# A change to a kernel

A Trainium2 kernel in Tile. Each change is traced through the code before it is run; then its result is given, and at the end why.

## The inputs

From the reference program:

~~~python
D_MODEL = 2048
BATCH = 1
SEQ = 256
DEPTH = 1
HEAD_DIM = 64
HEADS_PER_MIXER = 8
N_MIXERS = 4
MIX_WIDTH = N_MIXERS * HEADS_PER_MIXER * HEAD_DIM
D_FF = 4 * D_MODEL
QBLK = 128
EPS = 1e-6
NEG = -1e30
BIG = 1e30
N_BUCKETS = 32
MAX_EXACT = 16
MAX_DISTANCE = 4096
N_BIAS_HEADS = 3 * HEADS_PER_MIXER
NSA_KV_GROUPS = 2
NSA_Q_PER_GROUP = HEADS_PER_MIXER // NSA_KV_GROUPS
NSA_KV_WIDTH = NSA_KV_GROUPS * HEAD_DIM
NSA_CMP_LEN = 32
NSA_CMP_STRIDE = 16
NSA_CMP_HIDDEN = 256
NSA_SEL_LEN = 64
NSA_TOP_N = 16
NSA_WINDOW = 512
MOBA_BLOCK = 256
MOBA_TOPK = 3
LONGNET_PATTERNS = ((128, 1), (512, 4), (2048, 16))
GW = HEADS_PER_MIXER * HEAD_DIM
PROJ_SIZES = (
    GW, NSA_KV_WIDTH, NSA_KV_WIDTH, NSA_KV_WIDTH, NSA_KV_WIDTH, NSA_KV_WIDTH, NSA_KV_WIDTH, 3 * HEADS_PER_MIXER,
    GW, GW, GW,
    GW, GW, GW, HEADS_PER_MIXER,
    GW, GW, GW,
)
PROJ_WIDTH = 5920
GRID_W = 64
CTX_LEN = 256
HG_WIDTH = 1024
HY_WIDTH = D_MODEL - HG_WIDTH
HG_HEAD_DIM = 128
CHUNK = 64
def setup_inputs(seed=0):
    out = dict(first_inputs(seed))
    for name, value in second_inputs(seed + 1).items():
        if name != "x":
            out[name + "_2"] = value
    return out
def setup_inputs(seed=0):
    import zlib
    import numpy as np
    out = dict(_drawn_inputs(seed))
    spreads = {}
    factors = {'ctx_2': 8.0,
     'c_ctx_2': 8.0,
     'hgrn_lb_logits_2': 2.819,
     'hgrn_norm_g_2': 8.0,
     'hy_conv_b_2': 4.951,
     'flt_freq_2': 4.749,
     'norm2_g_2': 4.312}
    for name, (base, spread) in spreads.items():
        noise = np.random.default_rng([zlib.crc32(name.encode()), seed]).standard_normal(out[name].shape)
        drawn = base * np.exp(spread * noise) if base else spread * noise
        out[name] = __import__('jax').numpy.asarray(drawn.astype(out[name].dtype))
    for name, factor in factors.items():
        out[name] = (out[name] * factor).astype(out[name].dtype)
    return out
~~~

## The kernel

This version passes the check below. Parts that the changes do not touch are left out, as marked.

~~~python
import math
from contextlib import ExitStack
import numpy as np
import concourse.bass as bass
import concourse.tile as tile
from concourse import mybir
from concourse.masks import make_identity
F32 = mybir.dt.float32
F32R = mybir.dt.float32r
I32 = mybir.dt.int32
BF16 = mybir.dt.bfloat16
AF = mybir.ActivationFunctionType
# ... lines 13 to 15 left out
D = 2048
# ... lines 17 to 42 left out
    for tb in range(2):
# ... lines 44 to 69 left out
def layout(inputs):
# ... lines 71 to 79 left out
    flt = np.zeros((64, 2435), np.float32)
# ... lines 81 to 95 left out
class Account:
    def __init__(self):
        self.seen, self.last, self.rings, self.dma, self.part = {}, {}, {}, 0.0, 0.0
# ... lines 99 to 105 left out
    def after(self, eng, reads, writes):
        t = 0.0
        for ap, w in [(x, False) for x in reads] + [(x, True) for x in writes]:
            name, ks = self.keys(ap)
# ... lines 110 to 115 left out
    def note(self, eng, reads, writes, t):
        for ap, w in [(x, False) for x in reads] + [(x, True) for x in writes]:
            name, ks = self.keys(ap)
# ... lines 119 to 122 left out
class Meter:
    def __init__(self, eng, acc, cost, lag):
        self.eng, self.acc, self.cost, self.lag, self.t, self.table = eng, acc, cost, lag, 0.0, None
    def __getattr__(self, name):
# ... lines 127 to 129 left out
        def call(*a, **k):
            acc = self.acc
# ... lines 132 to 148 left out
class Ring:
    def __init__(self, pool, acc):
        self.pool, self.acc = pool, acc
    def tile(self, shape, dtype, tag=None, bufs=1, name=None):
        t = self.pool.tile(shape, dtype, tag=tag or name, bufs=bufs, name=name)
        ring = self.acc.rings.setdefault(tag or name, [])
        if len(ring) >= bufs:
            self.acc.last[t.tensor.name, "floor"] = self.acc.last.get(ring[-bufs], 0.0)
        ring.append(t.tensor.name)
        return t
# ... lines 159 to 162 left out
class Engines:
    def __init__(self, nc):
        self.nc = nc
        acc = self.acc = Account()
        self.tensor = Meter(nc.tensor, acc, pe_cost, 0.1)
        self.vector = Meter(nc.vector, acc, lambda name, a, k: (width(a[0]) + 65) / 960, 0.14)
        self.scalar = Meter(nc.scalar, acc, lambda name, a, k: (width(a[0]) + 290) / 1400, 0.2)
        self.gpsimd = Meter(nc.gpsimd, acc, lambda name, a, k: width(a[0]) / 420, 0.14)
        self.sync = Meter(nc.sync, acc, None, 0.1)
# ... lines 172 to 175 left out
    def __init__(self, src, nw, kind="mm", mm=None, ready=None, done=None):
        self.src, self.nw, self.kind, self.mm, self.ready, self.done = src, nw, kind, mm, ready, done
        self.wr = self.wh = self.wl = None
class Task:
    def __init__(self, gen, t):
        self.gen, self.over, self.kind, self.wait, self.need, self.t = gen, False, None, 0, {}, t
        self.advance()
    def advance(self):
        try:
            k = next(self.gen)
# ... lines 186 to 189 left out
            k = (k, 0, {})
        self.kind, self.wait, self.need = k
# ... lines 192 to 199 stand in the diff
        self.marks = {}
        self.avail = {"s": 2, "pt": 1, "o": 1, "big": 2, "acc": 4}
        for n in "XYR":
            for i in range(4):
                self.avail[n + str(i)] = 1
        self.avail.update(kv=4, aS=4, aP=3, K=1, Q=2)
        self.avail["B0"] = self.avail["B1"] = self.avail["A0"] = self.avail["E"] = 1
        self.ada_credit = 0.0
# ... lines 208 to 212 left out
    def spawn(self, gen, t=None):
        t = Task(gen, self.nc.acc.part if t is None else t)
        if not t.over:
            self.tasks.append(t)
        return t
    def queue(self, gens):
        self.lane.extend(gens)
    def has(self, need):
        return all(n() if k == "?" else self.avail[k] >= n for k, n in need.items())
    def take(self, **need):
        self.until(lambda: self.has(need))
        for k, n in need.items():
            self.avail[k] -= n
    def free(self, **res):
        for k, n in res.items():
            self.avail[k] += n
    def time(self, t):
        return max([t.t] + [self.free_at.get(b, 0.0) for k, n in t.need.items() if k in self.idle for b in self.idle[k][:n]])
    def pump(self, kind, passing=True):
# ... lines 232 to 234 left out
        for t in list(self.tasks):
# ... lines 236 to 257 left out
    def bank(self, kind, shape=(128, 512)):
# ... lines 259 to 262 left out
    def drop(self, t):
        kind, tag, _ = self.held.pop(id(t))
# ... lines 265 to 278 left out
    def until(self, cond):
        n = 0
        while not cond():
# ... lines 282 to 293 left out
            assert n < 500, "a task never ends"
    def mark(self, name):
        self.marks[name] = self.marks.get(name, 0) + 1
    def issue(self, u):
        u.wr = self.sb.tile([128, 2, 512], F32, tag="wr", bufs=5, name="wr")
        for dst, src in u.src(u.wr):
            self.nc.sync.dma_start(dst, src)
    def convert(self, u):
# ... lines 302 to 304 left out
        u.wh = self.sb.tile([128, 2, 512], F32R, tag="wh", bufs=3, name="wh")
        u.wl = self.sb.tile([128, 2, 512], F32R, tag="wl", bufs=3, name="wl")
# ... lines 307 to 309 left out
    def run(self, units):
        self.units.extend(units)
    def go(self):
        U = self.units
        nd = ncv = 0
        for i, u in enumerate(U):
            while nd < min(len(U), i + self.LA_DMA + 1):
# ... lines 317 to 320 left out
            while ncv < min(nd, i + min(i // 3, self.LA_CONV) + 1):
# ... lines 322 to 327 left out
            if u.done:
                u.done()
# ... lines 330 to 341 stand in the diff
            at, res = 0, []
            for c0, n in ranges:
                res.append((wr[:, :, at:at + n], w[k0:k0 + 256, c0:c0 + n].rearrange("(k p) n -> p k n", p=128)))
                at += n
            return res
        return src
    def group(self, w, k0, nk, ranges, mode, xh, xl, kt0, done, ready=None):
        nc = self.nc
        nw = sum(n for _, n in ranges)
        nu = nk // 256
        st = {}
        def make(j):
            def mm(u):
# ... lines 355 to 358 left out
                first, last = j == 0, j == nu - 1
                for k in range(2):
                    kt = kt0 + 2 * j + k
                    if mode == "F":
                        for n in range(nw // 128):
                            o = big[:, n * 256:n * 256 + 256]
                            c = slice(n * 128, n * 128 + 128)
                            for i, (a, b) in enumerate(((u.wh, xh()), (u.wh, xl()), (u.wl, xh()))):
                                nc.tensor.matmul(o, a[:, k, c], b[:, kt, :],
                                                 start=first and k == 0 and i == 0 and n % 2 == 0,
                                                 stop=last and k == 1 and i == 2, skip_group_check=True)
                    else:
                        for tb in range(2):
                            o = big[:, tb * 512:tb * 512 + nw]
                            s = slice(tb * 128, tb * 128 + 128)
                            for i, (a, b) in enumerate(((xh(), u.wh), (xh(), u.wl), (xl(), u.wh))):
                                nc.tensor.matmul(o, a[:, kt, s], b[:, k, :nw],
                                                 start=first and k == 0 and i == 0,
                                                 stop=last and k == 1 and i == 2, skip_group_check=True)
            return mm
        res = []
        for j in range(nu):
            last = j == nu - 1
# ... lines 382 to 396 left out
        for _ in range(3):
# ... lines 398 to 401 left out
    def transposed(self, src, r, tmp, gain, shift, hi, lo, mark):
# ... lines 403 to 410 left out
        for j in range(n + 1):
# ... lines 412 to 423 left out
            if j > 0:
                yield "V"
                jj, p = pend.pop(0)
                self.split(p.rearrange("p (k t) -> p k t", k=2), gain[:, 2 * jj:2 * jj + 2],
                           None if shift is None else shift[:, 2 * jj:2 * jj + 2],
                           hi[:, 2 * jj:2 * jj + 2], lo[:, 2 * jj:2 * jj + 2])
                self.drop(p)
                self.marks[mark] = 2 * jj + 2
    def split(self, p, gain, shift, hi, lo):
        nc = self.nc
        n, w = p.shape[1], p.shape[2]
        if shift is None:
            for k in range(n):
                g = gain[:, k:k + 1]
# ... lines 438 to 441 left out
        for k in range(n):
            nc.vector.tensor_scalar(t[:, k], p[:, k], gain[:, k:k + 1], shift[:, k:k + 1], OP.mult, OP.add)
        nc.scalar.activation(hi, t, AF.Copy)
        nc.vector.tensor_tensor(lo, t, hi.bitcast(F32), OP.subtract)
    def sq(self):
        return self.sm.tile([128, 512], F32, tag="sq", bufs=4, name="sq")
    def act_tiles(self, tag, name):
        return (self.sb.tile([128, NT, T], F32R, tag=tag + "h", name=name + "h"),
                self.sb.tile([128, NT, T], F32R, tag=tag + "l", name=name + "l"))
    def dump(self, name, ap):
        if self.dbg is not None and name in self.dbg:
            self.nc.scalar.dma_start(self.dbg[name], ap)
    def build(self):
        with ExitStack() as ctx:
            tc = self.tc
            self.sb = Ring(ctx.enter_context(tc.tile_pool(name="sb", bufs=1)), self.nc.acc)
            self.sm = Ring(ctx.enter_context(tc.tile_pool(name="sm", bufs=1)), self.nc.acc)
            self.ps = Ring(ctx.enter_context(tc.tile_pool(name="ps", bufs=1, space=PSUM)), self.nc.acc)
            ctx.enter_context(tc.manual_schedule())
# ... lines 461 to 470 stand in the diff
            self.go()
            assert not self.ada_left() and all(len(v) == n for v, n in
                                             ((self.idle["s"], 2), (self.idle["pt"], 1), (self.idle["o"], 1)))
    def setup(self):
        nc, sb, sm, A = self.nc, self.sb, self.sm, self.A
        self.X = sb.tile([128, 2, D], F32, tag="X", name="x")
        for c in range(0, D, 1024):
            for tb in range(2):
                nc.sync.dma_start(self.X[:, tb, c:c + 1024], A["x"][tb * 128:tb * 128 + 128, c:c + 1024])
        self.vec = sm.tile([128, sum(k for _, k in VECS)], F32, name="vec")
        nc.sync.dma_start(self.vec, A["p_vec"])
# ... lines 482 to 484 left out
        self.flt = sb.tile([128, 4096], F32, tag="R2l", name="flt")
# ... lines 486 to 491 left out
        ssq = sm.tile([128, 2], F32, tag="ssq", bufs=2, name="ssq")
        self.Y = sb.tile([128, 2, D], F32, tag="Y", name="scaled")
# ... lines 494 to 499 left out
        r = self.rsqrt(ssq, 1.0 / D)
        self.hT = self.act_tiles("R1", "hT")
        self.spawn(self.transposed(self.X, r, self.Y, self.kvec("g_mix_pre"), None, *self.hT, mark="hT"))
        self.spawn(self.prepare())
        nc.tensor.t = nc.acc.part
    def prepare(self):
        nc, sb, sm, A = self.nc, self.sb, self.sm, self.A
        yield ("V", 2, {})
        rel = self.tmp0[0:33, 384:1176]
        nc.sync.dma_start(rel, A["p_bias"])
        self.foxb = sm.tile([8, 1], F32, name="foxb")
# ... lines 511 to 519 stand in the diff
        nc.vector.tensor_scalar(self.silu, self.silu, 1.0, None, OP.add)
        nc.vector.reciprocal(self.silu, self.silu)
        nc.vector.tensor_tensor(self.silu, self.silu, cc, OP.mult)
# ... lines 523 to 529 left out
        nc.scalar.activation(lbt[:, 0:2], lbt[:, 0:2], AF.Exp)
        nc.vector.tensor_tensor(e1, e1, m, OP.add)
        nc.vector.reciprocal(e1, e1)
# ... lines 533 to 539 stand in the diff
        yield "V"
        bv = self.tmp0[0:16, 1176:1560]
        nc.vector.tensor_copy(bv, pb[0:16, 0:384])
# ... lines 543 to 553 left out
        self.mark("bias")
    def kvec(self, name):
        at = 0
        for n, k in VECS:
            if n == name:
                return self.vec[:, at:at + k]
            at += k
# ... lines 561 to 564 left out
    def mixer(self):
        A, sb = self.A, self.sb
        w = A["w_in"]
        xh, xl = (lambda: self.hT[0]), (lambda: self.hT[1])
        first = lambda j: self.marks.get("hT", 0) >= 2 * j + 2
        F = lambda rng, done, ready=None: self.group(w, 0, D, rng, "F", xh, xl, 0, done, ready)
        Tk = lambda rng, done: self.group(w, 0, D, rng, "T", xh, xl, 0, done)
        q4 = lambda: sb.tile([128, 4, 256], F32, tag="R3", bufs=4, name="r3")
        self.kv = {}
        def keep_f(key, scale, then=None):
            def done(big):
                yield ("V", 0, {"kv": 1})
                t = self.kv[key] = q4()
# ... lines 578 to 587 left out
        def keep_t(key, then=None):
            def done(big):
                yield ("V", 0, {"kv": 1})
                t = self.kv[key] = sb.tile([128, 2, 512], F32, tag="R3", bufs=4, name="r3")
# ... lines 592 to 606 left out
        U += F([(4384, 512)], keep_f("dq", -0.125)) + F([(4896, 512)], keep_f("dk", 1.0))
        U += Tk([(5408, 512)], keep_t("dv", lambda: self.start_full("d")))
# ... lines 609 to 614 stand in the diff
        wo = A["w_out"]
        oh, ol = (lambda: self.oT[0]), (lambda: self.oT[1])
        def part(n):
            def done(big):
                yield "V"
                if n == 0:
                    self.Y = sb.tile([128, 2, D], F32, tag="Y", name="mix")
# ... lines 622 to 629 left out
        def whole(n):
            def done(big):
                yield "V"
                if n == 0:
                    self.ssqp = self.sm.tile([128, 2, 4], F32, tag="ssqp", name="ssqp")
                    self.G = sb.tile([128, D], F32, tag="G", name="gain")
                    self.nc.scalar.dma_start(self.G, self.rowbc(self.A["g_mix_post"]))
                    self.X = sb.tile([128, 2, D], F32, tag="X", name="x")
                    for tb in range(2):
                        self.nc.scalar.dma_start(self.X[:, tb], self.A["x"][tb * 128:tb * 128 + 128, :])
                self.add_up(big, n)
                if n == 3:
                    self.spawn(self.after_mixer())
            return done
        U = []
        for n in range(4):
            U += self.group(wo, 0, 1536, [(n * 512, 512)], "T", oh, ol, 0, part(n),
                            lambda j: self.marks.get("oT", 0) >= 12)
        for n in range(4):
            U += self.group(wo, 1536, 512, [(n * 512, 512)], "T", oh, ol, 12, whole(n),
                            lambda j: self.marks.get("oT", 0) >= 16)
        self.run(U)
    def rowbc(self, ap):
        return bass.AP(tensor=ap.tensor, offset=ap.offset, ap=[[0, 128], [1, D]])
    def add_up(self, big, n, square=True, gain=True):
        nc = self.nc
        for tb in range(2):
# ... lines 657 to 687 left out
        self.h2T = self.act_tiles("R2", "h2T")
        yield from self.transposed(self.X, r, self.Y, self.kvec("g_mlp_pre"), None, *self.h2T, mark="h2T")
    def nsa_keys(self, big):
# ... lines 691 to 693 left out
        kv = self.nsakv = self.sb.tile([128, 2048], F32, tag="R3b", name="nsakv")
# ... lines 695 to 747 left out
    def compress(self, p):
# ... lines 749 to 758 left out
        hT = self.tmp0[:, 3928:4056].rearrange("p (a c) -> p a c", a=4)
# ... lines 760 to 782 left out
    def nsa_values(self, big):
# ... lines 784 to 790 left out
        self.gate = sm.tile([128, 2, 24], F32, name="gate")
        nc.scalar.activation(self.gate, z[:, :, 0:24], AF.Exp, scale=-1.0)
        yield "V"
        nc.vector.tensor_scalar(self.gate, self.gate, 1.0, None, OP.add)
        nc.vector.reciprocal(self.gate, self.gate)
        yield ("P", 0, {"pt": 1})
        p = self.bank("pt")
        for tb in range(2):
# ... lines 799 to 806 left out
        nc.scalar.activation(f[:, 1], f[:, 1], AF.Ln, bias=1.0)
# ... lines 808 to 814 left out
        self.mark("fox")
    def arena(self):
        a = self.ar = self.sb.tile([128, 4096], F32, tag="X", name="arena")
# ... lines 818 to 821 left out
        self.nc.scalar.dma_start(self.causal, self.A["c_causal"])
        self.cmpmask = a[:, 3584:3616].rearrange("p (t c) -> p t c", t=2)
        self.nc.scalar.dma_start(self.cmpmask, self.A["c_cmpmask"])
        self.nS = self.nP = self.nT = self.nO = self.nA = 0
        strip = self.sb.tile([128, 2, 8, 256], F32, tag="Y", name="strips")
        stripd = self.sb.tile([128, 8, 256], F32, tag="G", name="stripd")
        self.toeplitz(strip[:, 0], 0)
        self.toeplitz(strip[:, 1], 8)
        self.toeplitz(stripd, 16)
# ... lines 831 to 837 stand in the diff
            return True
        gens = [ready, self.nsa_cmp()]
# ... lines 840 to 842 left out
        self.queue(gens)
    def start_full(self, key):
        self.queue([self.attend(key, h, 0) for h in range(8)])
    def nsa_cmp(self):
        nc, sm = self.nc, self.sm
        yield ("P", 0, {"s": 2})
        q = self.kv["aq"]
        banks = [self.bank("s") for _ in range(2)]
# ... lines 851 to 870 left out
        nc.vector.tensor_tensor(m[:, 1], m[:, 0], self.gate[:, :, 0:8].rearrange("p t h -> p h t"), OP.mult)
        nc.vector.tensor_tensor(c, c, self.cmpmask[:, None].to_broadcast([128, 8, 2, 16]), OP.mult)
        nc.vector.tensor_tensor(c, c, m[:, 1, :, :, None].to_broadcast([128, 8, 2, 16]), OP.mult)
        self.mark("PC")
    def attend(self, key, h, w):
# ... lines 876 to 878 left out
        nsa, fox = key == "a", key == "c"
# ... lines 880 to 903 left out
        for tb, c0, n, u0 in ((0, 0, 128, 128), (1, 128, 256, 0)):
# ... lines 905 to 913 left out
        for tb, c0, n in ((0, 0, 128), (1, 128, 256)):
# ... lines 915 to 917 left out
        self.free(aS=1)
# ... lines 919 to 937 left out
        self.free(aP=1, kv=int(h == 7 and not nsa))
        o = self.po[pair][b:b + 64]
        last = not nsa or w == 1
        nc.tensor.matmul(o[:, 0:256], v(0), t[:, 0:256], start=w == 0, stop=False, skip_group_check=True)
        nc.tensor.matmul(o[:, 128:256], v(1), t[:, 256:384], start=False, stop=last and not nsa, skip_group_check=True)
        if nsa:
            nc.tensor.matmul(o[:, w * 128:w * 128 + 128], self.VC[0:nc_, h // 4], t[0:nc_, 384:512], start=False,
                             stop=last, skip_group_check=True)
        if last and b:
# ... lines 947 to 949 left out
            nc.scalar.activation(self.oT[0][:, kt], po[:, 0:256], AF.Copy)
            nc.vector.tensor_tensor(self.oT[1][:, kt], po[:, 0:256], self.oT[0][:, kt].bitcast(F32), OP.subtract)
            self.drop(po)
            self.mark("oT")
    def mlp(self, wu, wd, xt, mark, add):
        nc, sb = self.nc, self.sb
# ... lines 956 to 962 stand in the diff
                b = big.rearrange("p (a c) -> p a c", a=4)
                for i in range(2):
# ... lines 965 to 971 left out
                self.mark((mark, "up", g))
            return self.group(wu, 0, D, [(g * 512, 512)], "F", lambda: xt()[0], lambda: xt()[1], 0, done,
                              (lambda j: self.marks.get(mark, 0) >= 2 * j + 2) if g == 0 else None)
        def down(g):
            res = []
            for n in range(4):
                res += self.group(wd, g * 512, 512, [(n * 512, 512)], "T", lambda: st[g][0], lambda: st[g][1], 0,
                                  (lambda n: lambda big: add(big, n, g == 0, g == ng - 1))(n),
                                  lambda j: (mark, "up", g) in self.marks)
# ... lines 981 to 987 left out
        self.run(U)
    def mlp1(self):
        nc = self.nc
        def add(big, n, first, last):
            yield "V"
            if first and n == 0:
                self.Y = self.sb.tile([128, 2, D], F32, tag="Y", name="y")
                self.ssqp = self.sm.tile([128, 2, 4], F32, tag="ssqp", name="ssqp")
                self.G = self.sb.tile([128, D], F32, tag="G", name="gain")
                self.nc.scalar.dma_start(self.G, self.rowbc(self.A["g_mlp_post"]))
# ... lines 998 to 1001 left out
            else:
                self.add_up(big, n, last, last)
            if last and n == 3:
# ... lines 1005 to 1012 stand in the diff
        self.nc.scalar.dma_start(self.x2[:], self.X)
        self.uT = self.act_tiles("R2", "uT")
        yield from self.transposed(self.X, r, self.Y, self.gain1[:, 0], self.ada_k[:, 0, 0], *self.uT, mark="uT")
        self.mark("x2through")
    def plan_ada(self):
        nc, A = self.nc, self.A
# ... lines 1019 to 1022 left out
        self.grow = self.tc.dram_tile([2, D], F32, name="grow")
        w = A["w_ada_2"]
        st = {}
        loaded, halfway = [], []
        def context(g, ns, k, wr):
            if k == 0:
                st[g] = [self.sb.tile([128, 512], F32, tag="acc", bufs=4, name="acc") for _ in range(ns)]
            if ns == 2:
# ... lines 1031 to 1035 left out
        def latent(g, ns, k, wr):
            t, c = st[g][0], self.silu[:, k:k + 1]
            if k:
                nc.scalar.activation(wr, wr, AF.Copy, scale=c)
                nc.gpsimd.tensor_tensor(t, t, wr, OP.add)
            else:
# ... lines 1042 to 1070 stand in the diff
        bias = self.kvec("b_ada_2")[:, 4 * g:4 * g + 4]
        c4 = slice(4 * q, 4 * q + 4)
        for n, t in enumerate(acc):
# ... lines 1074 to 1078 left out
            self.free(acc=1)
# ... lines 1080 to 1082 left out
            nc.vector.tensor_tensor(dst, dst, bias, OP.add)
        part = ("shift, scale 1", "gate 1", "shift, scale 2", "gate 2")[(0, 0, 1, 2, 2, 3)[j]]
        self.mark(part)
        if self.marks[part] == 8 and j < 2:
# ... lines 1087 to 1089 left out
            self.mark("ada1")
        elif self.marks[part] == 8:
            nc.vector.scalar_tensor_tensor(self.gain2, self.ada_k[:, 3, 0], 1.0, self.kvec("norm2_g_2"), OP.add, OP.mult)
        elif j in (2, 5) and self.marks[part] == 4:
# ... lines 1094 to 1096 left out
            yield "V"
            b = self.sq()[0:16, 0:128]
# ... lines 1099 to 1107 stand in the diff
            nc.scalar.dma_start(c, self.A["ctx_2"][tb * 128:tb * 128 + 128, :])
            yield ("V", 2, {})
# ... lines 1110 to 1115 left out
            r = self.rsqrt(s, 1.0 / D, (128, 1), "cr")
# ... lines 1117 to 1127 left out
                           self.cT[0][:, k4, t128], self.cT[1][:, k4, t128])
                self.drop(p)
# ... lines 1130 to 1139 stand in the diff
        yield "V"
        for layer in range(2):
            nc.vector.tensor_scalar(h, p[0:64, 256:512], vt[:, 2 * layer:2 * layer + 1], vt[:, 1:2], OP.add, OP.mult)
            self.drop(p)
            nc.vector.tensor_scalar(n, h, 1.0 / (2.0 * math.pi), 12582912.0, OP.mult, OP.add)
            nc.vector.tensor_scalar(n, n, 12582912.0, None, OP.subtract)
            nc.vector.scalar_tensor_tensor(h, n, -6.28125, h, OP.mult, OP.add)
            nc.vector.scalar_tensor_tensor(h, n, -(2.0 * math.pi - 6.28125), h, OP.mult, OP.add)
            nc.vector.tensor_scalar(h, h, 3.1415925, -3.1415925, OP.min, OP.max)
            yield "V"
            nc.scalar.activation(h, h, AF.Sin)
            if layer == 0:
                yield ("P", 0, {"pt": 1})
# ... lines 1153 to 1159 stand in the diff
        for half in range(2):
# ... lines 1161 to 1167 stand in the diff
        kinds = (("s", "pt"), ("s", "o"))[half]
        need = {k: 1 for k in kinds}
        for tb in range(2):
# ... lines 1171 to 1178 stand in the diff
            nc.vector.tensor_tensor(g, b[1], win[:, 1, tb], OP.mult)
            for d in range(2):
# ... lines 1181 to 1194 left out
        for fb in range(2):
            yield ("P", 0, need)
            b = [self.bank(k) for k in kinds]
            for d in range(2):
                for tb in range(2):
                    nc.tensor.matmul(b[d], self.dft[:, d, tb, fb * 128:fb * 128 + 128], win[:, 1 - d, tb],
# ... lines 1201 to 1209 left out
        self.mark("filt")
        if self.marks["filt"] == 2:
# ... lines 1212 to 1221 left out
    def slot(self, name):
        if name[0] in "XY":
            if name[0] not in self.arenas:
                self.arenas[name[0]] = self.sb.tile([128, 4, 4, 256], F32, tag=name[0], name="ar" + name[0])
            return self.arenas[name[0]][:, int(name[1])]
        if name[0] == "R":
            if "R" not in self.arenas:
                self.arenas["R"] = [self.sb.tile([128, 4, 256], F32, tag="R3", bufs=4, name="arR") for _ in range(4)]
            return self.arenas["R"][int(name[1])]
        if name[0] == "B":
            if "B" not in self.arenas:
                self.arenas["B"] = self.sb.tile([128, 2, 4, 256], F32, tag="G", name="arB")
# ... lines 1234 to 1244 stand in the diff
                t = self.cv[half] = (self.slot(name).rearrange("p a b -> p (a b)").rearrange("p (a b) -> p a b", a=2) if half
                                     else self.states[:, :, 4:8].rearrange("p d h e -> p d (h e)"))
# ... lines 1247 to 1261 stand in the diff
            hh = half * 4 + h
            nc.vector.tensor_scalar(z[:, h], z[:, h], self.lb1[:, d, hh:hh + 1], self.lb[:, d, hh:hh + 1], OP.mult, OP.add)
# ... lines 1264 to 1271 stand in the diff
            for h in range(2):
                r = f[:, h, ::-1] if d == 0 else f[:, h]
# ... lines 1274 to 1291 left out
            for h in range(2):
                c = (2 * pr + h) * 128
# ... lines 1294 to 1296 left out
                                     skip_group_check=True)
            yield "V"
# ... lines 1299 to 1306 stand in the diff
    def block2(self):
        A, nc = self.A, self.nc
        w = A["w_in_2"]
        xh, xl = (lambda: self.uT[0]), (lambda: self.uT[1])
        ready = lambda j: self.marks.get("uT", 0) >= 2 * j + 2
        self.p2 = {}
        names = {(0, "zf"): "X0", (0, "zb"): "X1", (0, "v"): "Y0", (0, "q"): "Y1", (0, "g"): "Y2",
                 (1, "zf"): "R0", (1, "zb"): "R1", (1, "v"): "Y3", (1, "q"): "X0", (1, "g"): "X1",
                 (0, "hv"): "X2", (0, "h1"): "X3", (0, "h0"): "Y0", (1, "hv"): "R0", (1, "h1"): "R1", (1, "h0"): "R2"}
        extra = {(0, "zf"): "X2", (0, "zb"): "X3", (1, "zf"): "R2", (1, "zb"): "R3"}
        U = []
        def hgrn(half, kind):
            col = {"q": 0, "zf": 1024, "zb": 2048, "v": 3072, "g": 4096}[kind] + 512 * half
# ... lines 1320 to 1322 left out
            def done(big):
# ... lines 1324 to 1326 left out
                need["?"] = lambda: "x2through" in self.marks
                yield ("V", 0, need)
                t = self.p2[half, kind] = self.slot(name)
                if kind in ("zf", "zb"):
                    self.sigmoid_to(big, t, perm)
                    k = self.p2[half, "k" + kind[1]] = self.slot(extra[half, kind])
                    self.queue([self.gates(half, int(kind == "zb"), t, k)])
                elif kind == "g":
# ... lines 1335 to 1338 left out
                    self.queue([self.head(half, h) for h in range(4)])
# ... lines 1340 to 1368 left out
        for half in range(2):
            for kind in ("zf", "zb", "v", "q", "g"):
                U += hgrn(half, kind)
        for half in range(2):
# ... lines 1373 to 1386 left out
        def whole(n):
            def done(big):
                yield "V"
                if n == 0:
                    self.ssqp = self.sm.tile([128, 2, 4], F32, tag="ssqp", name="ssqp")
                    self.G = self.sb.tile([128, D], F32, tag="G", name="gain")
# ... lines 1393 to 1410 left out
        for tb in range(2):
# ... lines 1412 to 1414 left out
        for tb in range(2):
# ... lines 1416 to 1427 left out
        self.u2T = self.act_tiles("R2", "u2T")
# ... lines 1429 to 1450 left out
    def hgrn_room(self):
# ... lines 1452 to 1455 left out
        a = self.arenas["A"] = [self.sb.tile([128, 512], F32, tag="ad", bufs=6, name="arA") for _ in range(6)]
        acc = lambda n: self.sb.tile([128, 512], F32, tag="acc", bufs=4, name=n)
# ... lines 1458 to 1469 left out
    def head(self, half, h):
# ... lines 1471 to 1496 left out
        if half:
# ... lines 1498 to 1502 left out
            vt = room["vt"]
# ... lines 1504 to 1523 left out
        self.free(E=1)
# ... lines 1525 to 1543 left out
        self.free(K=1)
# ... lines 1545 to 1560 left out
        self.free(Q=1)
# ... lines 1562 to 1569 left out
        for tb in range(2):
# ... lines 1571 to 1576 left out
        for tb in range(2):
# ... lines 1578 to 1583 left out
            self.mixT = self.act_tiles("R1", "mixT")
# ... lines 1585 to 1593 left out
    def hyena(self, half):
# ... lines 1595 to 1610 left out
        for pr in range(2):
# ... lines 1612 to 1620 left out
        for fb in range(2):
            yield ("P", 0, {"s": 2})
            b = [self.bank("s") for _ in range(2)]
# ... lines 1624 to 1627 left out
            t = [self.sq() for _ in range(3)]
# ... lines 1629 to 1637 left out
        for pr in range(2):
            yield ("P", 0, {"o": 1})
            p = self.bank("o")
            for i in range(2):
                c = (2 * pr + i) * 128
# ... lines 1643 to 1647 left out
            for i in range(2):
                ct = half * 4 + 2 * pr + i
                uu, y = u[:, 2 * pr + i], self.sq()[:, 0:256]
                nc.vector.tensor_scalar(uu, uu, self.kvec("hy_bias_2")[:, ct:ct + 1], None, OP.mult)
                nc.vector.scalar_tensor_tensor(y, p[:, i * 256:i * 256 + 256], self.hyr[:, ct:ct + 1], uu, OP.mult, OP.add)
                nc.vector.tensor_tensor(y, y, x0[:, 2 * pr + i], OP.mult)
                self.keep_split(y, 8 + ct)
                self.mark("mixT")
            self.drop(p)
        if half == 0:
            self.free(X2=1, X3=1, Y0=1, Y1=1, Y2=1)
# ... lines 1659 to 1670 stand in the diff
                nc.scalar.activation(self.Y[:, 0, n * 512:n * 512 + 512], big[:, 0:512], AF.Copy)
                nc.vector.tensor_copy(self.Y[:, 1, n * 512:n * 512 + 512], big[:, 512:1024])
                self.drop(big)
            elif last:
# ... lines 1675 to 1680 left out
            if last and n == 3:
                r = self.norm_of()
                for c0 in range(0, D, 1024):
                    for tb in range(2):
                        x = self.X[:, tb, c0:c0 + 1024]
# ... lines 1686 to 1689 left out
                        nc.sync.dma_start(self.out[tb * 128:tb * 128 + 128, c0:c0 + 1024], x)
        self.mlp(self.A["w_mlp1_2"], self.A["w_mlp2_2"], lambda: self.u2T, "u2T", add)
def kernel(**inputs):
# ... lines 1693 to 1696 left out
    A = {n: nc.dram_tensor(f"in_{n}_dram", a.shape, mybir.dt.from_np(a.dtype), kind="ExternalInput").ap()
         for n, a in arrays.items()}
    out = nc.dram_tensor("out_0_dram", (T, D), F32, kind="ExternalOutput").ap()
    with tile.TileContext(nc) as tc:
        Builder(nc, tc, A, out, None).build()
    r = run_bass_kernel_spmd(nc, [{f"in_{n}_dram": a for n, a in arrays.items()}], core_ids=[0])
    return np.asarray(r.results[0]["out_0_dram"]).reshape(1, T, D)
~~~

## The check

Each version is built for the chip and then run in the instruction-level simulator with its race detector on. The run must end, and the outputs must be finite and agree with the reference within bounds. A version can fail by a data race, a semaphore race, a deadlock, NaN or inf, wrong values, a read of memory that it has not written, or a refusal by the build. The simulator fills memory that was never written with NaN and refuses most reads of bytes that still belong to an earlier tile. Tile gives a tile its slot at its first write; tiles of one tag take their slots in the order in which the code first writes them, while other ready work may be reordered; a deadlock over slots is found when the kernel is built.

## Change 1, to the kernel above

~~~diff
--- before.py
+++ after.py
@@ -192,8 +192,8 @@
 class Builder:
     LA_DMA, LA_CONV = 4, 2
     AHEAD = 99
-    RATE = 1.6, 1.0
-    CAP, LAG = 3.0, 99.0
+    RATE = 0.8, 1.0, 0.4
+    CAP, EARLY = 3.0, 1.5
     def __init__(self, nc, tc, A, out, dbg):
         self.nc, self.tc, self.A, self.out, self.dbg = Engines(nc), tc, A, out, dbg
         self.units, self.tasks, self.lane = [], [], []
@@ -330,12 +330,9 @@
             self.pump("P")
         self.until(lambda: not self.tasks and not self.lane)
     def ada(self):
-        if self.marks.get("hT", 0) < 16:
-            return
-        self.ada_credit = min(self.CAP, self.ada_credit + (self.RATE[0] if self.ada_left() > 256 else self.RATE[1]))
-        nc = self.nc
-        while (self.ada_credit >= 1 and self.ada_left() and max(nc.vector.t, nc.scalar.t) < nc.tensor.t + self.LAG and
-               self.ada_step()):
+        rate = self.RATE["u2T" in self.marks and 2 or "h2T" in self.marks and 1 or 0]
+        self.ada_credit = min(self.CAP, self.ada_credit + rate)
+        while self.ada_credit >= 1 and self.ada_left() and self.ada_step():
             self.ada_credit -= 1
     def cols(self, w, k0, ranges):
         def src(wr):
@@ -461,10 +458,8 @@
             self.setup()
             self.plan_ada()
             self.mixer()
-            for half, kind in ((0, "v"), (0, "zf")):
-                self.run(self.ctx_group(half, kind))
             self.mlp1()
-            for half, kind in ((0, "zb"), (1, "v"), (1, "zf"), (1, "zb")):
+            for half, kind in ((0, "v"), (0, "zf"), (0, "zb"), (1, "v"), (1, "zf"), (1, "zb")):
                 self.run(self.ctx_group(half, kind))
             self.block2()
             self.mlp2()
@@ -511,9 +506,6 @@
         nc.sync.dma_start(self.foxb, A["p_fox"])
         self.phi_w2 = self.flt[:, 3072:3328].rearrange("p (a k d) -> p a k d", a=2, k=2)
         nc.sync.dma_start(self.phi_w2, A["p_phi"])
-        nc.sync.dma_start(self.flt[0:64, 0:2435], A["p_flt"])
-        self.dft = sb.tile([128, 2, 2, 256], F32, tag="G", name="dft")
-        nc.sync.dma_start(self.dft, A["c_dft"])
         cc = self.vec[:, 64:96]
         self.silu = sm.tile([128, 32], F32, name="silu")
         nc.scalar.activation(self.silu, cc, AF.Exp, scale=-1.0)
@@ -533,7 +525,6 @@
         nc.vector.tensor_tensor(self.lb, m, e1, OP.mult)
         nc.vector.tensor_scalar(self.lb1, self.lb, -1.0, 1.0, OP.mult, OP.add)
         self.mark("silu")
-        self.spawn(self.filters())
         yield ("P", 0, {"s": 1})
         pb = self.bank("s")
         nc.tensor.matmul(pb[0:16, 0:384], rel[:, 0:16], rel[:, 24:408], start=True, stop=True)
@@ -609,6 +600,7 @@
         last = U[-1].done
         def through():
             last()
+            self.spawn(self.filters())
             self.spawn(self.context())
         U[-1].done = through
         self.run(U)
@@ -831,7 +823,7 @@
         self.strip, self.stripd = strip[:, :, :, ::-1], stripd[:, :, ::-1]
     def start_nsa(self):
         def ready():
-            if not all(n in self.marks for n in ("cmp", "fox", "bias")) or self.marks.get("filt") != 2:
+            if not all(n in self.marks for n in ("cmp", "fox", "bias")):
                 return False
             self.arena()
             self.oT = self.act_tiles("R2", "oT")
@@ -956,7 +948,7 @@
         st = {}
         def up(g):
             def done(big):
-                yield ("V", 0, {"?": lambda: self.marks.get(("ctx", 0))})
+                yield "V"
                 h = sb.tile([128, 4, 256], F32R, tag="R3", bufs=4, name="uph")
                 l = sb.tile([128, 4, 256], F32R, tag="R3", bufs=4, name="upl")
                 st[g] = (h, l)
@@ -1005,8 +997,7 @@
                 self.spawn(self.after_mlp1())
         self.mlp(self.A["w_up"], self.A["w_down"], lambda: self.h2T, "h2T", add)
     def after_mlp1(self):
-        yield "V"
-        assert not self.ada_left()
+        yield ("V", 0, {"?": lambda: not self.ada_left(1)})
         r = self.residual(self.X)
         self.dump("x2", self.X)
         self.x2 = self.tc.dram_tile([128, 2, D], F32, name="x2")
@@ -1042,29 +1033,32 @@
                 nc.scalar.activation(t, wr, AF.Copy, scale=c)
             if k == 15:
                 self.spawn(self.ada_sum(g, st.pop(g)), nc.gpsimd.t)
-        todo = [(g, 2 if g < 8 else 1, k) for g in list(range(0, 8)) + list(range(12, 20)) + list(range(8, 12)) +
-                list(range(20, 24)) for k in range(16)]
+        todo = [[(g, 2 if g < 8 else 1, k) for g in gs for k in range(16)]
+                for gs in (range(12, 16), (*range(0, 8), *range(16, 20), *range(8, 12)), range(20, 24))]
+        starts = ("hT", "h2T", "u2T")
         def step():
             moved = False
             if halfway:
                 latent(*halfway.pop(0))
-                moved = True
             if loaded:
                 g, ns, k, wr, at = loaded[0]
-                if at <= nc.tensor.t and (k or self.avail["acc"] >= ns):
+                if at <= nc.tensor.t + self.EARLY and (k or self.avail["acc"] >= ns):
                     if k == 0:
                         self.avail["acc"] -= ns
                     context(g, ns, k, wr)
                     halfway.append(loaded.pop(0)[:4])
                     moved = True
-            if todo and len(loaded) < 4:
-                g, ns, k = todo.pop(0)
+                    if ns == 1:
+                        latent(*halfway.pop(0))
+            i = next((i for i in range(3) if todo[i]), 0)
+            while todo[i] and self.marks.get(starts[i], 0) >= 16 and len(loaded) < 4:
+                g, ns, k = todo[i].pop(0)
                 wr = self.sb.tile([128, 512], F32, tag="ad", bufs=6, name="ad")
                 nc.sync.dma_start(wr, w[k * 128:k * 128 + 128, g * 512:g * 512 + 512])
                 loaded.append((g, ns, k, wr, nc.acc.dma + 2.0))
-                moved = True
             return moved
-        self.ada_step, self.ada_left = step, lambda: len(todo) + len(loaded) + len(halfway)
+        self.ada_step = step
+        self.ada_left = lambda i=2: sum(len(t) for t in todo[:i + 1]) + len(loaded) + len(halfway)
     def ada_sum(self, g, acc):
         nc = self.nc
         j, q = divmod(g, 4)
@@ -1099,9 +1093,13 @@
             nc.vector.tensor_copy(b, p[0:16, 0:128])
             self.drop(p)
             nc.gpsimd.dma_start(self.grow[j // 3].rearrange("(k p) -> k p", p=128), b)
+            if j == 5:
+                self.G = self.sb.tile([128, D], F32, tag="G", name="gain")
+                nc.scalar.dma_start(self.G, self.rowbc(self.grow[1]))
+                self.mark("gate 2 row")
     def context(self):
         nc, sm = self.nc, self.sm
-        yield ("V", 0, {"?": lambda: "ada1" in self.marks and self.marks.get("oT", 0) >= 12})
+        yield ("V", 0, {"?": lambda: "ada1" in self.marks and self.marks.get("filt") == 2})
         self.cT = self.act_tiles("R1", "cT")
         for tb in range(2):
             c = self.sb.tile([128, D], F32, tag="R3b", name="ctx")
@@ -1130,10 +1128,17 @@
         self.mark("cT")
     def filters(self):
         nc, sm = self.nc, self.sm
-        ar = self.flt
-        w3 = ar[0:64, 0:2048]
-        zT, w1, w2, vt = ar[0:33, 2048:2304], ar[0:33, 2304:2368], ar[0:64, 2368:2432], ar[0:64, 2432:2435]
-        h, n = ar[0:64, 2436:2692], ar[0:64, 2692:2948]
+        yield ("V", 0, {"?": lambda: self.marks.get("oT", 0) >= 12 and not self.ada_left(0)})
+        tiles = [self.sb.tile([128, 512], F32, tag="ad", bufs=6, name="flt") for _ in range(6)]
+        w3 = [t[0:64] for t in tiles[0:4]]
+        small, hn = tiles[4][0:64, 0:387], tiles[5][0:64]
+        zT, w1, w2, vt = small[0:33, 0:256], small[0:33, 256:320], small[:, 320:384], small[:, 384:387]
+        h, n = hn[:, 0:256], hn[:, 256:512]
+        nc.sync.dma_start(small, self.A["p_flt"][:, 2048:2435])
+        for i in range(4):
+            nc.sync.dma_start(w3[i], self.A["p_flt"][:, i * 512:i * 512 + 512])
+        self.dft = self.sb.tile([128, 2, 2, 256], F32, tag="R3b", name="dft")
+        nc.sync.dma_start(self.dft, self.A["c_dft"])
         yield ("P", 0, {"pt": 1})
         p = self.bank("pt")
         nc.tensor.matmul(p[0:64, 256:512], w1, zT, start=True, stop=True, skip_group_check=True)
@@ -1153,7 +1158,6 @@
                 p = self.bank("pt")
                 nc.tensor.matmul(p[0:64, 256:512], w2, h, start=True, stop=True)
                 yield "V"
-        yield ("V", 0, {"?": lambda: self.marks.get("hT", 0) >= 16})
         self.hyss = sm.tile([128, 8], F32, name="hyss")
         self.hyr = sm.tile([128, 8], F32, name="hyr")
         self.spec = self.tc.dram_tile([2, 2, 128, 2, 512], F32, name="spec")
@@ -1161,7 +1165,7 @@
             self.spawn(self.spectrum(half, h, w3))
     def spectrum(self, half, h, w3):
         nc, A = self.nc, self.A
-        place = self.sb.tile([128, 8, 512], F32, tag="XY"[half], name="spectrum")
+        place = self.sb.tile([128, 8, 512], F32, tag=("R1h", "R1l")[half], name="spectrum")
         win, kk = [place[:, 4 * i:4 * i + 4].rearrange("p (d t) c -> p d t c", d=2) for i in range(2)]
         for d in range(2):
             nc.sync.dma_start(win[:, d], A["c_win"][d, :, half * 512:half * 512 + 512].rearrange("(t p) c -> p t c", p=128))
@@ -1171,8 +1175,7 @@
             yield ("P", 0, need)
             b = [self.bank(k) for k in kinds]
             for d in range(2):
-                c0 = d * 1024 + half * 512
-                nc.tensor.matmul(b[d], h[:, tb * 128:tb * 128 + 128], w3[:, c0:c0 + 512], start=True, stop=True)
+                nc.tensor.matmul(b[d], h[:, tb * 128:tb * 128 + 128], w3[2 * d + half], start=True, stop=True)
             yield "V"
             f, g = win[:, 0, tb], self.sq()
             nc.vector.tensor_tensor(f, b[0], f, OP.mult)
@@ -1234,11 +1237,10 @@
             return self.arenas["B"][:, int(name[1])]
         raise KeyError(name)
     def ctx_group(self, half, kind):
-        name = {(0, "zb"): "R0", (1, "v"): "B0", (1, "zf"): "R1", (1, "zb"): "B1"}.get((half, kind))
+        name = {(0, "zf"): "R0", (0, "zb"): "R1", (1, "v"): "B0", (1, "zf"): "R2", (1, "zb"): "R3"}.get((half, kind))
         col = {"zf": 1024, "zb": 2048, "v": 3072}[kind] + 512 * half
-        row = lambda n: self.sb.tile([128, 4, 256], F32, tag="R3", bufs=4, name=n)
         def done(big):
-            yield ("V", 0, {name: 1} if name else {"?": lambda: self.avail["kv"] == 4})
+            yield ("V", 0, {name: 1} if name else {})
             if self.states is None:
                 self.states = self.sb.tile([128, 2, 8, 128], F32, tag="R3b", name="states")
             if kind == "v":
@@ -1247,15 +1249,14 @@
                 self.nc.scalar.activation(t[:, 0], big[:, 0:512], AF.Copy)
                 self.nc.vector.tensor_copy(t[:, 1], big[:, 512:1024])
             else:
-                t = self.slot(name) if name else row("ctxz")
+                t = self.slot(name)
                 self.sigmoid_to(big, t, False)
-                k = None if name else row("ctxk")
-                self.queue([self.ctx_state(half, int(kind == "zb"), name, t, k)])
+                self.queue([self.ctx_state(half, int(kind == "zb"), name, t)])
             self.drop(big)
         return self.group(self.A["w_in_2"], 0, D, [(col, 512)], "T" if kind == "v" else "F",
                           lambda: self.cT[0], lambda: self.cT[1], 0, done,
                           (lambda j: "cT" in self.marks) if (half, kind) == (0, "v") else None)
-    def ctx_state(self, half, d, name, z, ks):
+    def ctx_state(self, half, d, name, z):
         nc, sm = self.nc, self.sm
         yield ("V", 0, {"?": lambda: not half or self.marks.get(("ctx", 0)) == 2})
         for h in range(4):
@@ -1264,8 +1265,7 @@
         for pr in range(2):
             yield "V"
             f = z[:, 2 * pr:2 * pr + 2]
-            k = (ks[:, 2 * pr:2 * pr + 2] if ks is not None else
-                 self.sb.tile([128, 512], F32, tag="acc", bufs=4, name="ctxk").rearrange("p (h t) -> p h t", h=2))
+            k = self.sb.tile([128, 512], F32, tag="acc", bufs=4, name="ctxk").rearrange("p (h t) -> p h t", h=2)
             nc.vector.tensor_scalar(k, f, -1.0, 1.0, OP.mult, OP.add)
             nc.scalar.activation(f, f, AF.Ln)
             yield "V"
@@ -1299,8 +1299,7 @@
             h0 = half * 4 + 2 * pr
             nc.vector.tensor_copy(self.states[:, d, h0:h0 + 2], p[:, 0:256].rearrange("p (h e) -> p h e", h=2))
             self.drop(p)
-        if name:
-            self.free(**{name: 1})
+        self.free(**{name: 1})
         self.mark(("ctx", half))
         if half and self.marks[("ctx", half)] == 2:
             self.free(B0=1)
@@ -1659,12 +1658,10 @@
     def mlp2(self):
         nc = self.nc
         def add(big, n, first, last):
-            yield "V"
+            yield ("V", 0, {"?": lambda: not last or "gate 2 row" in self.marks})
             if first and n == 0:
                 self.Y = self.sb.tile([128, 2, D], F32, tag="Y", name="y2")
                 self.ssqp = self.sm.tile([128, 2, 4], F32, tag="ssqp", name="ssqp")
-                self.G = self.sb.tile([128, D], F32, tag="G", name="gain")
-                nc.scalar.dma_start(self.G, self.rowbc(self.grow[1]))
                 self.G2 = self.sb.tile([128, D], F32, tag="R3b", name="gain")
                 nc.scalar.dma_start(self.G2, self.rowbc(self.A["final_norm_g_2"]))
             if first:
~~~

### Trace

1. The hunks, in diff order.
- Class constants: `RATE` gets three entries, `EARLY` replaces `LAG`.
- `ada`: the rate is picked by mark; the `hT` gate and the clock gate go.
- `build`: all six `ctx_group`s now follow `mlp1`.
- `prepare`: the DMAs of `p_flt` (into tag R2l) and `c_dft` (into tag G) go, as does `spawn(self.filters())`.
- `mixer`: `through` spawns `filters`.
- `start_nsa`: the `filt` wait goes.
- `mlp`: `up` no longer waits for `("ctx", 0)`.
- `after_mlp1`: an assert becomes a wait on `ada_left(1)`.
- `plan_ada`: three stages.
- `ada_sum`: allocates G and marks "gate 2 row".
- `context`: waits for `filt`.
- `filters`: six tiles of tag `ad`, `dft` in R3b.
- `spectrum`: `place` in R1h/R1l, `w3` is a list.
- `ctx_group`, `ctx_state`: slots R0 to R3 and B0, `k` always from `acc`.
- `mlp2`: waits for the row and no longer loads G.

2. Does the new `p_flt` layout hold the same numbers? `small` takes columns 2048:2435, which is 387 wide: zT 0:256, w1 256:320, w2 320:384, vt 384:387. Old offsets minus 2048 give 0, 256, 320 and 384. `w3[i]` holds columns i*512 onward; the old `c0 = d * 1024 + half * 512` is block 2d+half, and the new index is `w3[2 * d + half]`. For d=1, half=1 that is block 3, column 1536. All 64 rows of the host array `np.zeros((64, 2435))` are loaded. `h` and `n` are 256 columns each of one 512-wide tile, and `h` is written by VectorE before Sin reads it. The values match, and the matmul operands stay in SBUF.

3. Can the six `ad` tiles collide with the ada stream? `filters` waits on `not self.ada_left(0)`, which sums `todo[0]`, `loaded` and `halfway`. At zero, every ad tile of groups 12 to 15 has had its reads emitted. `step` then selects i=1, whose load needs `h2T` >= 16. The opposite order matters too: a stage-1 ad load on the sync queue before the spectra have emitted their `w3` matmuls would block later weight loads, and could deadlock. `h2T` is made only after `whole(3)`, which needs oT 16 and 32 units of w_out, while `filters` opens at oT 12. Each spectrum has two tb and two fb rounds, all with atomic bank needs. No printed wait orders `filt` before `h2T`; the gap is wide, but the `pump` lines are left out. This stays a small risk.

4. Does stage 0 finish in time? It has 4 groups times 16, so 64 items at 0.8 per unit. The projections are more than 90 units (5920 columns, 8 units per group) and w_out adds 32, so about 100 credits or more. The first call only loads and returns False, leaving the credit. Each ns=1 item runs `context`, then `latent` in the same step, and `halfway` holds one entry at most. `silu` must be emitted first: `prepare` writes it early, while loads wait for `hT` 16, near the end of `transposed`. The count closes.

5. Tags R1h and R1l: hT, spectrum, cT, mixT. `filters` is spawned in `through`, after the last w_in unit's matmuls, so hT's reads are emitted. `place` is 8*512*4 = 16384 bytes, equal to 16*256*4 of an act tile. `context` now needs `filt` == 2 before cT. The lines after that mark are left out.

6. Tag R3b: nsakv, dft, ctx, states, G2. oT >= 12 was already the gate of `context`, which wrote this tag. Is that enough for nsakv? It needs the NSA heads among the first twelve pairs; the lane is queued in order with "d" last, as `start_full("d")` follows the last projection. dft is 4 KiB in an 8 KiB tag. Its last reads shown are in `spectrum`, before `filt`. A later reader through `self.dft` in `hyena` would be in left-out lines; the earlier dft also lost its G slot to `stripd`, so a reload there is implied.

7. Was the removed `filt` wait of `start_nsa` still guarding something? It kept `arena` (X), strips (Y), `stripd` (G) and oT (R2) off the filter tiles. None of those tags is used by filters now. `phi_w2` in R2l is read under `compress`, covered by "cmp"; tmp0's bias part is covered by "bias". X and Y of `transposed` end with `hT` 16, which every projection's later units require. It closes.

8. Stage 1 has 16 groups, 256 items, at 1.0 per unit. mlp1 has 16*(8+8) = 256 units; the stage opens near unit 7, so it ends a few units into the context groups. Is there a cycle? `after_mlp1` waits for `ada_left(1)`; stage 2 cannot refill `loaded`, since it needs `u2T`. `context` needs ada1, from groups 0 to 7, the first 128 items, so cT is due mid-mlp1. The first ctx unit waits on "cT" only. No cycle.

9. `ctx_state` takes `acc` tiles without reserving `avail`. At that time the ada stream is on groups 8 to 11 with ns=1. The first `ctx_state` follows ctx unit 16, when stage 1 should have drained. Even late, one or two accumulators leave two of four slots. A deadlock would need all four held.

10. `up` drops its wait: tag R3 gets uph/upl after attention, because w_out needed oT 16, and the old ctxz/ctxk rows are gone. `slot("R0")` allocates four R3 tiles in a ctx `done`, after every `down` unit has been issued. R0 to R3 are taken and freed by name, so block2's R0 (`zf` of half 1) waits. `states[:, :, 4:8]` holds v until `("ctx", 0)` == 2, which half 1 awaits. B1 is no longer taken or freed, and stays at 1.

11. G at the end: `ada_sum` for j=5 runs after `u2T` 16, so block2's gain has been used. The row is read on the scalar queue after the gpsimd write of `grow[1]`; the Trainium skill gives no order between DMAs except through the completion semaphore, which Tile inserts for the tracked dram tile. Stage 2 has 64 items at 0.4 over 256 units, about 102 credits, so the row is ready by about unit 165. The last `down` adds wait on "gate 2 row". After block2's gain load `self.G` is rebound only there, and in `mlp2` only the last group's adds read it.

12. `gain2` needs groups 12 to 19: stages 0 and 1, both complete before uT. `marks[part] == 8` fires on the second of j=3 and j=4 in either order. Gate 1's row is in stage 1, long before block2's gain load.

13. Weighing: no fault is certain on the printed lines. The riskiest new access is the `ad` reuse by `filters` against stage-1 loads; `not self.ada_left(0)` closes one side and the `h2T` start the other, the latter by distance rather than by a wait. The forecast is a pass, with deadlock as the main alternative.

Verdict before the run: it passes the check (chance of passing: 76 in 100).

### Result

The version passed the check.

## Why change 1 passed

A near version produced NaN or inf:

~~~text
NonfiniteError: grow_163 has 262144 nan elements, 100%
~~~

From that version to this one (the hunks that bear on the fault; 4 others are left out):

~~~diff
--- before.py
+++ after.py
@@ -1094,4 +1094,8 @@
             self.drop(p)
             nc.gpsimd.dma_start(self.grow[j // 3].rearrange("(k p) -> k p", p=128), b)
+            if j == 5:
+                self.G = self.sb.tile([128, D], F32, tag="G", name="gain")
+                nc.scalar.dma_start(self.G, self.rowbc(self.grow[1]))
+                self.mark("gate 2 row")
     def context(self):
         nc, sm = self.nc, self.sm
@@ -1655,10 +1659,8 @@
         nc = self.nc
         def add(big, n, first, last):
-            yield "V"
+            yield ("V", 0, {"?": lambda: not last or "gate 2 row" in self.marks})
             if first and n == 0:
                 self.Y = self.sb.tile([128, 2, D], F32, tag="Y", name="y2")
                 self.ssqp = self.sm.tile([128, 2, 4], F32, tag="ssqp", name="ssqp")
-                self.G = self.sb.tile([128, D], F32, tag="G", name="gain")
-                nc.scalar.dma_start(self.G, self.rowbc(self.grow[1]))
                 self.G2 = self.sb.tile([128, D], F32, tag="R3b", name="gain")
                 nc.scalar.dma_start(self.G2, self.rowbc(self.A["final_norm_g_2"]))
~~~

The place most likely to break is the gate-2 row, `self.grow[1]`. Its weights are now groups 20 to 23, which load only once `u2T` reaches 16, so `ada_sum` writes the row in the middle of `mlp2`. The version holds because `if j == 5:` loads `self.G` right after the `nc.gpsimd.dma_start` that writes the row, then marks "gate 2 row", and the last adds wait through `not last or "gate 2 row" in self.marks`.

The near version loaded `self.G` at `if first and n == 0:`, when few of the 64 stage-2 items could have been earned (its rate is not printed; this version's is 0.4 per unit). The read was thus emitted before its write. The message fits: `rowbc` reads 128 × 2048 = 262144 elements, all NaN, from `grow`. That the row was `grow[1]` is likely, since the message names no row; `grow[0]` belongs to stage 1.

The deciding rule is the check's statement that unwritten memory is NaN, with a point from the code: a read emitted before the write has no earlier writer to wait for. The kernel before the change also loaded at `first and n == 0`; there `assert not self.ada_left()` in `after_mlp1` had all ada items issued before block 2.

On a chip. No chip run of this version is shown, and a pass in the simulator leaves that open.

The trace in hindsight. Step 11 decided it: the row is read after the write of `grow[1]`, and the last `down` adds wait on the mark. Its counts hold: 64 / 0.4 = 160 units, within the 256 of `mlp2`. The pass settles for the simulator step 3's doubt about `ad` slots: the build found no deadlock, so the passing version does not have that fault. It also bears out step 5's cT reuse and step 6's nsakv and dft reuse, which rested on left-out lines and an implied reload. Step 11's claim on which adds of `mlp2` read `self.G` rested on left-out lines too.

To carry over. When a producer is moved later in a generated schedule, find every read of its DRAM row and check that the read is emitted after the write, by placement or by a mark, since a mark on a later use does not help a load already issued.
